# A change to a kernel

A Trainium2 kernel in raw Bass. Each change is traced through the code before it is run; then its result is given, and at the end why.

## The inputs

From the reference program:

~~~python
D_MODEL = 1024
BATCH = 1
SEQ = 256
DEPTH = 2
N_MIXERS = 2
CONV_CHANNELS = D_MODEL
CONV_WIDTH = 31
HEAD_DIM = 64
HEADS_PER_GROUP = 4
DILATION_PAIRS = ((128, 1), (512, 4), (2048, 16))
N_GROUPS = len(DILATION_PAIRS)
N_HEADS = N_GROUPS * HEADS_PER_GROUP
D_ATTN = N_HEADS * HEAD_DIM
N_BUCKETS = 32
REL_MAX_DISTANCE = 2048
D_FF = -(-8 * D_MODEL // (3 * 256)) * 256
EPS = 1e-6
N_CONV_LAYERS = (DEPTH + 1) // 2
N_ATTN_LAYERS = DEPTH // 2
NEG_INF = -1e30
N_EVEN = (DEPTH + 1) // 2
N_ODD = DEPTH // 2
A_HEADS = D_MODEL // (4 * HEAD_DIM)
B_HEADS = D_MODEL // (2 * HEAD_DIM)
IDX_HEADS = 8
IDX_DIM = 64
TOPK_MAX = 256
C_HEADS = D_MODEL // HEAD_DIM
C_KV_HEADS = C_HEADS // 4
WINDOW = 128
FFN_HIDDEN = ((8 * D_MODEL // 3 + 255) // 256) * 256
Q_BLOCK = 128
NORM_EPS = 1e-6
EVEN_COLS = sum(EVEN_SIZES)
ODD_SIZES = (C_HEADS * HEAD_DIM, C_KV_HEADS * HEAD_DIM, C_KV_HEADS * HEAD_DIM)
ODD_COLS = sum(ODD_SIZES)
_drawn_inputs = setup_inputs
def setup_inputs(seed=0):
    out = dict(first_inputs(seed))
    for name, value in second_inputs(seed + 1).items():
        if name != "x":
            out[name + "_2"] = value
    return out
def setup_inputs(seed=0):
    import zlib
    import numpy as np
    out = dict(_drawn_inputs(seed))
    spreads = {}
    factors = {'conv_b_pw1': 4.965,
     'conv_b_dw': 2.94,
     'conv_ln_b': 5.83,
     'conv_b_pw2': 3.888,
     'norm_mix_2': 3.503,
     'norm_ffn_2': 7.197,
     'qn_a_2': 8.0,
     'kn_a_2': 8.0,
     'lam_q1_2': 4.285,
     'lam_k1_2': 3.817,
     'lam_q2_2': 8.0,
     'lam_k2_2': 8.0,
     'subln_a_2': 8.0,
     'qn_b_2': 8.0,
     'kn_b_2': 8.0,
     'qn_c_2': 106.715,
     'kn_c_2': 150.932,
     'sinks_c_2': 200.0}
    for name, (base, spread) in spreads.items():
        noise = np.random.default_rng([zlib.crc32(name.encode()), seed]).standard_normal(out[name].shape)
        drawn = base * np.exp(spread * noise) if base else spread * noise
        out[name] = __import__('jax').numpy.asarray(drawn.astype(out[name].dtype))
    for name, factor in factors.items():
        out[name] = (out[name] * factor).astype(out[name].dtype)
    return out
~~~

## The kernel

This version passes the check below. Parts that the changes do not touch are left out, as marked.

~~~python
from contextlib import ExitStack
import numpy as np
import concourse.bass as bass
from concourse import mybir
F32 = mybir.dt.float32
F32R = mybir.dt.float32r
ALU = mybir.AluOpType
ACT = mybir.ActivationFunctionType
AX = mybir.AxisListType
P = 128
T = 256
D = 1024
KD = 8
KF = 22
EPS = 1e-6
UW = T + 28
TW = T + 64
NB = P + T
NR = 24
NEG = -1e30
BLK = 8
RAW = 5
RING = 6
LOOK = RING - 1
ARAW = 3
N_ADA = 2 * 6 * D // P
ADA_GROUP = 16
VECS = [("nm0", 8), ("nm1", 8), ("nf0", 8), ("nf1", 8), ("fin", 8), ("bp1", 16),
        ("bdw", 8), ("lng", 8), ("lnb", 8), ("bp2", 8), ("nm2", 16), ("nf2", 16), ("adab", 96),
        ("qna", 1), ("kna", 1), ("qnb", 1), ("knb", 1), ("qnc", 1), ("knc", 1), ("sub", 1)]
VCOL = {}
_n = 0
for _name, _w in VECS:
    VCOL[_name] = _n
    _n += _w
NVEC = _n
NROW = 4 * 64 + 16
VEC_FIRST = VCOL["bdw"]
X_PARTS = ((0, 2), (2, 4), (4, 8))
FIRST_BLOCKS = 4
# ... lines 41 to 48 stand in the diff
        self.order = tuple(order or range(kts))
        self.lead = lead
        self.seq = ([(n, kt) for kt in self.order for n in range(lead)]
                    + [(m, kt) for n in range(lead, tiles) if n - 1 not in double
                       for kt in self.order for m in ((n, n + 1) if n in double else (n,))])
PRODUCTS = [
    Product("pw1", 16, KD, 4), Product("pw2", 8, KD, 4),
    Product("gu0", 44, KD, 3, banks=(0, 1, 2, 3, 4, 5)), Product("dn0", 8, KF, 3, banks=(0, 1, 2, 3, 4, 5)),
    Product("mixd", 18, KD, 2, double=(12, 14, 16), banks=(0, 1, 2, 3)),
    Product("outd", 8, 6, 2, (0, 2, 4, 1, 3, 5), banks=(0, 1, 2, 3)),
    Product("gu1", 44, KD, 3, banks=(0, 1, 2, 3, 4, 5)), Product("dn1", 8, KF, 3, banks=(0, 1, 2, 3, 4, 5)),
    Product("mixe", 23, KD, 2, banks=(0, 1, 2)), Product("oute", 8, KD, 3, (0, 1, 4, 5, 2, 6, 3, 7), banks=(0, 1, 2)),
    Product("gu2", 44, KD, 3, banks=(0, 1, 2, 3, 4, 5)), Product("dn2", 8, KF, 3, banks=(0, 1, 2, 3, 4, 5)),
    Product("mixo", 12, KD, 2, banks=(0, 1, 2)), Product("outo", 8, KD, 3, banks=(0, 1, 2)),
    Product("gu3", 44, KD, 3, banks=(0, 1, 2, 3, 4, 5)), Product("dn3", 8, KF, 3, banks=(0, 1, 2, 3, 4, 5)),
]
PROD = {p.name: p for p in PRODUCTS}
def number_products():
    block = slot = mm = 0
    bank_slot, unit_mm = {}, {}
    for p in PRODUCTS:
        p.first_slot, p.block, p.slot, p.bank, p.before, p.tile_mm, p.tile_unit = slot, {}, {}, {}, {}, {}, {}
        for nt in range(p.tiles):
# ... lines 72 to 80 left out
        for nt, kt in p.seq:
# ... lines 82 to 84 left out
        for nt, kt in p.seq:
# ... lines 86 to 180 left out
    def __init__(self, cols_, kind, before=None):
        self.kind = [kind(c) for c in cols_]
        n = dict(before.total) if before else {"query": 0, "key": 0, "value": 0, "plain": 0, "norm": 0, "bank": 0}
        self.no, self.norm, self.bank = [], [], []
# ... lines 185 to 213 left out
BANK7_E = counted(dout=1, sweigh=1)
def item(what, k):
    return ITEMS_E[what[0] + "score", k // 2 if what == "sturn" else k] - 1
class Queue:
    def __init__(self, e):
        self.e, self.had, self.n, self.own = e, {}, {}, None
    def wait_ge(self, sem, value):
        if self.had.get(sem.num, 0) < value:
            self.had[sem.num] = value
            self.e.wait_ge(sem, value)
    def then_inc(self, ins, sem, by=1):
        self.n[sem.num] = self.n.get(sem.num, 0) + by
        self.own = (sem, self.n[sem.num])
        ins.then_inc(sem, by)
    def settle(self):
        self.wait_ge(*self.own)
class Signals:
    def __init__(self, new):
        self.vec, self.vecb, self.k128 = new("vec"), new("vecb"), new("k128")
        self.xs = [new(f"xs{i}") for i in range(len(X_PARTS))]
        self.row, self.kdist, self.wq, self.koh = new("row"), new("kdist"), new("wq"), new("koh")
        self.rel, self.kmask, self.bd, self.out = new("rel"), new("kmask"), new("bd"), new("out")
        self.raw = [new(f"raw{i}") for i in range(RAW)]
        self.ara = [new(f"ara{i}") for i in range(ARAW)]
        self.uw = [new(f"uw{i}") for i in range(3)]
        self.ur = [new(f"ur{i}") for i in range(3)]
        self.tb = [new(f"tb{i}") for i in range(2)]
        self.be = [new(f"be{i}") for i in range(2)]
        self.bo = [new(f"bo{i}") for i in range(3)]
        self.hi, self.lo, self.mm, self.ev = new("hi"), new("lo"), new("mm"), new("ev")
        self.hi0, self.lo0 = new("hi0"), new("lo0")
        self.hh, self.hl = new("hh"), new("hl")
        self.sq, self.sqa, self.tot = new("sq"), new("sqa"), new("tot")
        self.sq2, self.sqa2, self.tot2 = new("sq2"), new("sqa2"), new("tot2")
        self.sd, self.rst, self.twa, self.twb, self.xf = new("sd"), new("rst"), new("twa"), new("twb"), new("xf")
        self.ada, self.crow, self.cond = new("ada"), new("crow"), new("cond")
        self.amod, self.sh, self.gn = new("amod"), new("sh"), new("gn")
        self.silu, self.gm, self.gh, self.gl = new("silu"), new("gm"), new("gh"), new("gl")
        self.nx, self.nhh, self.nhl = new("nx"), new("nhh"), new("nhl")
        self.eps, self.id32, self.uz, self.dg, self.sig, self.u = new("eps"), new("id32"), new("uz"), new("dg"), new("sig"), new("u")
        self.relm, self.bv, self.cvt, self.cva, self.lnp, self.lnv = (
            new("relm"), new("bv"), new("cvt"), new("cva"), new("lnp"), new("lnv"))
        self.lnt, self.lnx, self.lnq, self.lnf, self.lns, self.lnh, self.lnl = (
            new("lnt"), new("lnx"), new("lnq"), new("lnf"), new("lns"), new("lnh"), new("lnl"))
        self.colt, self.colc, self.dsc, self.dmax, self.dex = new("colt"), new("colc"), new("dsc"), new("dmax"), new("dex")
        self.dlog, self.de1, self.dsh, self.dtr, self.dpt = new("dlog"), new("de1"), new("dsh"), new("dtr"), new("dpt")
        self.dwe, self.dhh, self.dhl = new("dwe"), new("dhh"), new("dhl")
        self.qsq, self.bon, self.b5, self.qex = new("qsq"), new("bon"), new("b5"), new("qex")
        self.kr, self.qf, self.kc, self.pl, self.vb = new("kr"), new("qf"), new("kc"), new("pl"), new("vb")
        self.gqk, self.lam, self.lamx, self.iw, self.esc = new("gqk"), new("lam"), new("lamx"), new("iw"), new("esc")
        self.relu, self.sco, self.top, self.sel = new("relu"), new("sco"), new("top"), new("sel")
        self.em, self.ex, self.efa, self.esp = new("em"), new("ex"), new("efa"), new("esp")
        self.etr, self.b6, self.ewe, self.b7 = new("etr"), new("b6"), new("ewe"), new("b7")
        self.dsq, self.dno, self.dln, self.yhh, self.yhl = new("dsq"), new("dno"), new("dln"), new("yhh"), new("yhl")
        self.sk, self.osc, self.om, self.oex, self.ofa = new("sk"), new("osc"), new("om"), new("oex"), new("ofa")
        self.osp, self.otr, self.opt, self.owe, self.ohh, self.ohl = (
            new("osp"), new("otr"), new("opt"), new("owe"), new("ohh"), new("ohl"))
def program(nc, wall, ada, x_in, vec_in, crow_in, wq_in, row_in, rel_in, k128, kdist, koh, kmask, kbias, scratch, uscr, out):
    with ExitStack() as ctx:
        S = Signals(lambda name: ctx.enter_context(nc.semaphore("s_" + name)))
# ... lines 274 to 286 left out
        SQA, SQB = sb("SQA", [P, T]), sb("SQB", [P, T])
        ident, ones, bones = sb("ident", [P, P]), sb("ones", [P, P]), sb("bones", [P, P])
        vec, row = sb("vec", [P, NVEC]), sb("row", [P, NROW])
        MOD, GM, FG = sb("MOD", [P, 96]), sb("GM", [P, 4, 8]), sb("FG", [P, 8])
# ... lines 291 to 299 left out
        bank = [ctx.enter_context(nc.psum_tensor(f"ps{i}", [P, 512], F32)) for i in range(8)]
        with ExitStack() as st:
            U = sb("U", [P, KD, 31 + T], F32, st)
            CV = sb("CV", [P, KD, T], F32, st)
            DG = [sb(f"DG{i}", [P, 32, 32], F32, st) for i in range(3)]
            UR = [sb(f"UR{i}", [P, 4, UW], F32, st) for i in range(3)]
            SQ8 = sb("SQ8", [P, KD, T], F32, st)
            id32, wq = sb("id32", [P, 32], F32, st), sb("wq", [P, KD, 32], F32, st)
# ... lines 308 to 365 left out
        def tensor_program():
            pe = Queue(nc.tensor)
            def product(name, hh, hl, width, ready, after=None, before=None, middle=None, later=None):
                p, tokens = PROD[name], (hh, hl, width, ready)
                for nt, kt in p.seq:
# ... lines 371 to 375 left out
                    u, c = divmod(p.block[nt, kt], BLK)
# ... lines 377 to 406 left out
            def total(i):
                pe.wait_ge(S.k128, 48)
                pe.wait_ge(S.sqa, 6 * (i + 1))
                pe.e.matmul(bank[7][:, 0:T], ones[:, :], SQA[:, :], start=True, stop=False)
                pe.wait_ge(S.sq, 8 * (i + 1))
                pe.then_inc(pe.e.matmul(bank[7][:, 0:T], ones[:, :], SQB[:, :], start=False, stop=True), S.tot)
            def norm_ready(i):
                def ready(kt):
                    pe.wait_ge(S.hl, 8 * i + kt + 1)
                    if i >= 4:
                        pe.wait_ge(S.sh, 2 * (i - 3))
                return ready
            def convolution():
                def taps(j):
                    bk = bank[5 + j % 2]
                    pe.wait_ge(S.dg, j + 1)
                    pe.wait_ge(S.ur[j % 3], 64 * (j // 3 + 1))
                    if j >= 2:
                        pe.wait_ge(S.cva if j - 2 < SHIFT else S.lnx, j - 1)
                    for m in range(8):
                        for r in range(4):
                            ins = pe.e.matmul(bk[32 * r:32 * r + 32, 0:T], DG[j % 3][:, 8 * r + m, :],
                                              UR[j % 3][:, r, 4 * m:4 * m + T], start=(m == 0), stop=(m == 7))
                    pe.then_inc(ins, S.cvt)
# ... lines 431 to 443 stand in the diff
                        pe.wait_ge(S.sd, 1)
# ... lines 445 to 460 stand in the diff
                        pe.then_inc(shift, S.lnt)
                    pe.wait_ge(S.lnq, j + 1)
                    square = over_channels(bank[0], SQ8[:, j, :], j)
                pe.then_inc(square, S.lnt)
                product("pw2", HH[LN_SET], HL[LN_SET], T, lambda kt: pe.wait_ge(S.lnl, kt + 1))
            def feed_forward(f):
                i = FFN_NORM[f]
                def after(nt):
                    if nt == 0 and f not in NORMED:
                        total(i)
                def before(kt):
                    if kt == TOTAL_AT and f in NORMED:
                        total(i)
                other = 1 - NORM_SET[i]
                later = (NORMED[f], HH[other], HL[other], T, lambda kt: pe.wait_ge(S.nhl, normed_tiles(f, kt))) if f in NORMED else None
                product(f"gu{f}", HH[NORM_SET[i]], HL[NORM_SET[i]], T + 2 if f >= 2 else T, norm_ready(i), after, before, None, later)
                product(f"dn{f}", GH, GL, T, lambda kt: pe.wait_ge(S.gl, KF * f + kt + 1))
            def scores(bk, q, k):
                pe.e.matmul(bk[:, 0:128], q[:, 0:128], k[:, 0:128], start=True, stop=True)
                return pe.e.matmul(bk[:, 128:384], q[:, 128:256], k[:, 0:256], start=True, stop=True)
            def turn(bk, s):
# ... lines 482 to 558 left out
            def even():
# ... lines 560 to 570 left out
                def step(what, k):
# ... lines 572 to 606 left out
                    if what == "dnorm":
                        pe.wait_ge(S.b6, BANK6_E[what, k] - 1)
                        pe.wait_ge(S.dsq, k + 1)
                        pe.then_inc(pe.e.matmul(bank[6][:, 0:T], ones[:, :], eTD[:, :], start=True, stop=True), S.dno)
                def slot(s):
                    if s == 1:
                        total(4)
                        pe.wait_ge(S.sqa2, 6)
                        pe.e.matmul(bank[6][:, 0:T], ones[:, :], SQC[:, :], start=True, stop=False)
                        pe.wait_ge(S.sq2, 8)
                        pe.then_inc(pe.e.matmul(bank[6][:, 0:T], ones[:, :], SQD[:, :], start=False, stop=True), S.tot2)
# ... lines 618 to 674 left out
        def scalar_program():
            ac = Queue(nc.scalar)
            made = [0]
            def act(o, i, func, sem, **kw):
                ac.then_inc(ac.e.activation(o, i, func, **kw), sem)
            def load(o, i, sem):
                ac.then_inc(ac.e.dma_start(o, i), sem, 16)
            def highs(upto):
                for v in range(made[0], upto + 1):
# ... lines 684 to 686 left out
                    if v == 0:
                        f = FIRST_BLOCKS * P
                        act(whi[0][:, 0:f], raw[0][:, 0:f], ACT.Copy, S.hi0)
                        act(whi[0][:, f:], raw[0][:, f:], ACT.Copy, S.hi)
                        continue
                    act(whi[v % RING][:, :], raw[v % RAW][:, :], ACT.Copy, S.hi)
# ... lines 693 to 698 left out
            def norm_high(i, nt):
# ... lines 700 to 704 left out
                act(HH[NORM_SET[i]][:, nt, 0:T], X[:, nt, :], ACT.Copy, S.hh, scale=gain(i, nt))
            def square(i, nt):
                streamed(i, nt)
                if nt in (0, KD - 1):
                    ac.wait_ge(S.tot, i)
                    act((SQB if nt else SQA)[:, :], X[:, nt, :], ACT.Square, S.sq)
# ... lines 711 to 714 left out
            def square2(nt):
# ... lines 716 to 720 left out
                act(o[:, :], X[:, nt, :], ACT.Square, S.sq2, scale=V("fin", nt))
            def root(k, src, eps, free, value):
                if free is not None:
                    ac.wait_ge(free, value)
                act(RST[k % 2][:, :], src, ACT.Sqrt, S.sd, bias=eps[:, 0:1], scale=1.0 / D)
# ... lines 726 to 743 left out
                for kt in p.order if before else ():
                    before(kt)
                    highs(min(p.block[0, kt] // BLK + LOOK, N_UNITS - 1))
                for nt in range(p.tiles):
                    highs(split_to(name, nt))
                    if i is not None:
                        if nt == 0:
                            ac.settle()
                            warm()
                        norm_high(i, nt)
                        square(i, nt)
                        if i == 4:
                            square2(nt)
            def inverse_root(o, src, scale):
                ac.wait_ge(S.eps, 2)
                act(o[:, :], src, ACT.Ln, S.sd, bias=epsb[:, 0:1], scale=scale)
                ac.settle()
                act(o[:, :], o[:, :], ACT.Exp, S.rst, scale=-0.5)
            def convolution():
                log_exp()
                ac.wait_ge(S.vec, 16)
                def taps_out(j):
                    ac.wait_ge(S.u, j + 1)
# ... lines 767 to 774 stand in the diff
                        load(UR[j % 3][32 * c:32 * c + 32, :, :], src, S.ur[j % 3])
                def taps(j):
                    ac.wait_ge(S.cvt, j + 1)
                    ac.wait_ge(S.vecb, 16)
                    act(CV[:, j, :], bank[5 + j % 2][:, 0:T], ACT.Identity, S.cva, bias=V("bdw", j))
                for kt in range(KD):
                    norm_high(0, kt)
                    if kt % 2:
                        highs(kt // 2)
                    for m in {3: (0, 1, 2), 5: (3, 4), 7: (5, 6, 7)}.get(kt, ()):
                        square(0, m)
                for nt in range(16):
                    highs(at_first(split_to("pw1", nt), nt))
                    if nt == 0:
                        ac.wait_ge(S.tot, 1)
# ... lines 790 to 812 stand in the diff
                act(SQB[:, :], bank[7][:, 0:T], ACT.Square, S.lnq, scale=1.0 / D)
                ac.wait_ge(S.lnv, 1)
                inverse_root(RST[1], SQA[:, :], 1.0)
                for kt in range(KD):
                    ac.wait_ge(S.lnf, kt + 1)
                    act(SQ8[:, kt, :], CV[:, kt, :], ACT.Silu, S.lns, bias=V("lnb", kt))
                    ac.settle()
                    act(HH[LN_SET][:, kt, 0:T], SQ8[:, kt, :], ACT.Copy, S.lnh)
                residual("pw2", 1)
                ac.wait_ge(S.crow, 16)
                act(cond[:, :], cond[:, :], ACT.Silu, S.cond)
            def feed_forward(f):
                i, name, p = FFN_NORM[f], f"gu{f}", PROD[f"gu{f}"]
                def normed_high(kt):
                    ac.wait_ge(S.nx, normed_tiles(f, kt))
                    ac.wait_ge(S.mm, end_mm(NORMED_PUT[f]))
                    act(HH[1 - NORM_SET[i]][:, kt, 0:T], TX[kt % 4][:, :], ACT.Identity, S.nhh, bias=mod(f - 2, 3, kt))
                for s in range(2 * KF + 2):
                    if s == 0 and f in NORMED:
                        highs(first_unit(name) + LOOK)
                        norm_root(i)
                    if s < 2 * KF:
# ... lines 835 to 841 left out
                    if s % 2 and m >= 1:
# ... lines 843 to 847 left out
                        act(GH[:, m - 1, :], TG[N % 3][:, :], ACT.Copy, S.gh)
# ... lines 849 to 860 left out
            def dilated():
                def step(what, hs):
                    heads = (hs, hs + 4, hs + 8)
                    ST = aST[hs % 2]
                    if what == "exp":
                        ac.wait_ge(S.dmax, 7 * hs + 7)
                        for g in range(3):
                            for i, (a, b) in enumerate(QB):
                                act(aS[hs % 2][:, g, a:b], aS[hs % 2][:, g, a:b], ACT.Exp, S.dex, scale=1.0,
# ... lines 870 to 875 left out
                    if what == "turn":
                        for n in range(3 * hs, 3 * hs + 3):
# ... lines 878 to 880 left out
                            act(aP[n % 6][:, :], bank[6 + n % 2][:, 0:384], ACT.Copy, S.dpt)
                    if what == "weigh":
                        ac.wait_ge(S.mm, end_mm("gu0"))
                        for g, h in enumerate(heads):
                            ac.wait_ge(S.dwe, 3 * hs + max(g, 1) + 1)
                            act(HH[YD_SET][rows64(h), h // 2, 0:T], bank[4 + g // 2][rows64(h), g % 2 * T:g % 2 * T + T],
                                ACT.Copy, S.dhh)
# ... lines 888 to 900 left out
            def project(tiles, name, s, gain, outs):
                k = tiles.kind
                m = (s - 6) // 2
                if s % 2 == 0 and 0 <= m < len(k) and k[m] == "key":
                    ac.wait_ge(S.kr, tiles.no[m] + 1)
                    for rs, o in outs(m):
                        ins = ac.e.activation(o, TM[m % 6][rs, :], ACT.Copy, scale=gain(m)[rs, :])
                    ac.then_inc(ins, S.kc)
                m = (s - 4) // 2
                if s % 2 == 0 and 0 <= m < len(k) and k[m] != "plain":
                    ac.wait_ge(S.bon, tiles.bank[m] + 1)
                    if k[m] == "value":
                        act(outs(m), bank[5][:, 0:T].rearrange("p (a b) -> p a b", a=2), ACT.Copy, S.b5)
                    else:
                        q = TQ[tiles.norm[m] % 3]
                        act(q[:, :], bank[5][:, 0:T], ACT.Ln, S.b5, bias=epsb[:, 0:1], scale=1.0 / 64)
                        ac.settle()
                        act(q[:, :], q[:, :], ACT.Exp, S.qex, scale=-0.5)
# ... lines 919 to 931 left out
            def even():
# ... lines 933 to 943 left out
                def step(what, k):
# ... lines 945 to 947 left out
                    if what == "index":
                        for h in (2 * k, 2 * k + 1):
# ... lines 950 to 952 left out
                            act(eRL[h % 2][:, :], bank[3 + h % 2][:, 0:384], ACT.Relu, S.relu, scale=0.125)
                    if what in ("dexp", "sexp"):
                        j = item(what, k)
                        ac.wait_ge(S.em, 5 * j + 5)
                        for g in range(2):
                            for i, (a, b) in enumerate(QB):
                                act(eS[j % 3][:, g, a:b], eS[j % 3][:, g, a:b], ACT.Exp, S.ex, scale=0.125,
                                    bias=eST[j % 3][:, 1, 2 * g + i:2 * g + i + 1],
                                    accum_out=eST[j % 3][:, 2, 2 * g + i:2 * g + i + 1])
                    if what in ("dturn", "sturn"):
# ... lines 963 to 966 left out
                        act(eP[n % 5][:, :], bank[6][:, 0:384], ACT.Copy, S.b6)
# ... lines 968 to 972 left out
                    if what == "dnorm":
                        ac.wait_ge(S.dno, k + 1)
                        act(eTD[:, :], bank[6][:, 0:T], ACT.Ln, S.b6, bias=epsb[:, 0:1], scale=1.0 / 128)
                        ac.settle()
                        act(eTD[:, :], eTD[:, :], ACT.Exp, S.dln, scale=-0.5)
                    if what == "dout":
                        ac.wait_ge(S.b7, BANK7_E[what, k])
                        act(HH[YE_SET][:, k, 0:T], eOB[k % 2][:, :], ACT.Copy, S.yhh)
                    if what == "sweigh":
                        ac.wait_ge(S.ewe, WEIGHED_E[what, k])
                        act(HH[YE_SET][:, 4 + k, 0:T], bank[7][:, 0:T], ACT.Copy, S.yhh)
                def slot(s):
                    if s % 2 and s < 46:
                        highs(split_to("mixe", s // 2))
                    if s == 1:
                        ac.wait_ge(S.tot, 5)
                        act(TMP[8][:, :], bank[7][:, 0:T], ACT.Copy, S.twa, scale=EPS)
# ... lines 990 to 999 left out
            def odd():
# ... lines 1001 to 1009 left out
                def step(what, hp):
                    if what == "exp":
                        ac.wait_ge(S.om, 7 * hp + 7)
                        ST = oST[hp % 3]
                        for g in range(2):
                            for i, (a, b) in enumerate(QB):
                                act(oS[hp % 3][:, g, a:b], oS[hp % 3][:, g, a:b], ACT.Exp, S.oex, scale=0.125,
                                    bias=ST[:, 1, 2 * g + i:2 * g + i + 1], accum_out=ST[:, 2, 2 * g + i:2 * g + i + 1])
                        act(ST[:, 4, :], ST[:, 4, :], ACT.Exp, S.oex)
                    if what == "turn":
# ... lines 1020 to 1022 left out
                        act(oP[hp % 8][:, :], bank[6][:, 0:384], ACT.Copy, S.opt)
                    if what == "weigh":
                        ac.wait_ge(S.mm, end_mm("gu2"))
                        ac.wait_ge(S.owe, hp + 1)
                        act(HH[YO_SET][:, hp, 0:T], bank[7][:, 0:T], ACT.Copy, S.ohh)
# ... lines 1028 to 1047 left out
        def vector_program():
            dv = Queue(nc.vector)
            made, ada_at = [0], [0]
            def tt(o, a, b, op, sem):
                dv.then_inc(dv.e.tensor_tensor(o, a, b, op), sem)
# ... lines 1053 to 1068 left out
            def lows(upto):
                for v in range(made[0], upto + 1):
                    if v == 0:
                        f = FIRST_BLOCKS * P
                        dv.wait_ge(S.hi0, 1)
                        tt(wlo[0][:, 0:f], raw[0][:, 0:f], whi[0][:, 0:f].bitcast(F32), ALU.subtract, S.lo0)
                        dv.wait_ge(S.hi, 1)
                        tt(wlo[0][:, f:], raw[0][:, f:], whi[0][:, f:].bitcast(F32), ALU.subtract, S.lo)
                        continue
                    dv.wait_ge(S.hi, v + 1)
                    tt(wlo[v % RING][:, :], raw[v % RAW][:, :], whi[v % RING][:, :].bitcast(F32), ALU.subtract, S.lo)
# ... lines 1080 to 1082 left out
            def norm_low(i, nt):
                dv.wait_ge(S.hh, 8 * i + nt + 1)
                stt(HL[NORM_SET[i]][:, nt, 0:T], X[:, nt, :], gain(i, nt), HH[NORM_SET[i]][:, nt, 0:T].bitcast(F32),
                    ALU.mult, ALU.subtract, S.hl)
# ... lines 1087 to 1098 left out
            def shift(i):
                c = {4: 0, 5: 24, 6: 48, 7: 72}[i]
                src = MOD[:, c:c + 8].unsqueeze(2).broadcast_to([P, KD, 2])
# ... lines 1102 to 1104 left out
                dv.then_inc(dv.e.tensor_copy(hh, src), S.sh)
                dv.settle()
                tt(hl, src, hh.bitcast(F32), ALU.subtract, S.sh)
# ... lines 1108 to 1111 left out
            def residual(name, i, scale, op, before=None):
# ... lines 1113 to 1118 left out
                for nt in range(p.tiles):
# ... lines 1120 to 1128 left out
                    if j == 4:
                        dv.wait_ge(S.xf, KD)
                    else:
                        dv.wait_ge(S.hl, 8 * j + nt + 1)
                    stt(X[:, nt, :], ps[:, 0:T], scale(nt), X[:, nt, :], op, ALU.add, S.ev)
                    if i is not None and nt == p.tiles - 1:
                        norm_low(i, nt)
                    if nt == p.tiles - 1:
                        lows(low_to(name, nt))
            def convolution():
                dv.then_inc(dv.e.memset(epsb[:, :], EPS), S.eps)
                dv.then_inc(dv.e.memset(epse[:, :], EPS * EPS), S.eps)
                dv.then_inc(dv.e.memset(U[:, :, 0:30], 0.0), S.uz)
                dv.then_inc(dv.e.memset(U[:, :, 30 + T:31 + T], 0.0), S.uz)
                dv.wait_ge(S.vec, 16)
                for kt in range(KD):
                    norm_low(0, kt)
                    if kt % 2:
                        lows(kt // 2)
                dv.wait_ge(S.k128, 48)
                tt(id32[:, :], ident[:, 0:32], ident[:, 32:64], ALU.add, S.id32)
# ... lines 1150 to 1155 stand in the diff
                        dv.wait_ge(S.relm, 1)
                        dv.wait_ge(S.kmask, 16)
                        tt(bvec[:, :], bank[7][0:12, 0:NB], msk[:, :], ALU.add, S.bv)
                    n, t = nt // 2, TMP[nt % 8]
                    ps = ended("pw1", nt)
                    if nt >= 8:
                        dv.wait_ge(S.u, n - 3)
                    tt(t[:, :], ps[:, 0:T], rooted("pw1")[:, :], ALU.mult, S.ev)
                    if nt % 2:
                        dv.wait_ge(S.sig, n + 1)
# ... lines 1166 to 1181 stand in the diff
                    stt(CV[:, kt, :], bank[5 + kt % 2][:, 0:T], V("bdw", kt), SQB[:, :], ALU.add, ALU.subtract, S.lnx)
                def centred(kt):
                    dv.wait_ge(S.lnt, 2)
                    dv.wait_ge(S.lnx, kt + 1)
                    dv.wait_ge(S.lnq, KD + 1)
                    stt(CV[:, kt, :], bank[7][:, 0:T], -1.0 / D, CV[:, kt, :], ALU.mult, ALU.add, S.lnx)
                dv.wait_ge(S.lnt, 3)
                dv.wait_ge(S.lnq, KD + 1)
                stt(SQA[:, :], bank[0][:, 0:T], 1.0 / D, SQB[:, :], ALU.mult, ALU.subtract, S.lnv)
                for kt in range(3):
                    centred(kt)
                for kt in range(KD + 2):
                    if kt < KD:
                        dv.wait_ge(S.rst, 2)
                        dv.wait_ge(S.lnx, KD + kt + 1)
                        stt(CV[:, kt, :], CV[:, kt, :], V("lng", kt), RST[1][:, :], ALU.mult, ALU.mult, S.lnf)
                    if kt + 3 < KD:
                        centred(kt + 3)
                    if kt >= 2:
                        dv.wait_ge(S.lnh, kt - 1)
                        tt(HL[LN_SET][:, kt - 2, 0:T], SQ8[:, kt - 2, :], HH[LN_SET][:, kt - 2, 0:T].bitcast(F32),
                           ALU.subtract, S.lnl)
                residual("pw2", 1, lambda nt: V("bp2", nt), ALU.add)
            def feed_forward(f, scale):
# ... lines 1206 to 1210 left out
                def normed_low(kt):
                    other = 1 - NORM_SET[i]
                    dv.wait_ge(S.nhh, normed_tiles(f, kt))
                    stt(HL[other][:, kt, 0:T], TX[kt % 4][:, :], mod(f - 2, 3, kt), HH[other][:, kt, 0:T].bitcast(F32),
                        ALU.add, ALU.subtract, S.nhl)
                for s in range(2 * KF + 3):
# ... lines 1217 to 1231 left out
                    if s % 2 == 0 and s >= 4:
# ... lines 1233 to 1235 left out
                        tt(GL[:, m, :], TG[N % 3][:, :], GH[:, m, :].bitcast(F32), ALU.subtract, S.gl)
# ... lines 1237 to 1276 left out
                residual(f"dn{f}", i + 1 if f < 3 else None, scale, ALU.mult)
# ... lines 1278 to 1281 left out
            def dilated():
                def step(what, hs):
# ... lines 1284 to 1299 left out
                    if what == "log":
# ... lines 1301 to 1308 left out
                        tt(by_group(E1), by_group(LSE), GMX.unsqueeze(1).broadcast_to([P, 3, 2]), ALU.subtract, S.dlog)
                    if what == "share":
# ... lines 1311 to 1318 left out
                        tt(by_group(FA), by_group(FA), SUM.unsqueeze(1).broadcast_to([P, 3, 2]), ALU.mult, S.dsh)
# ... lines 1320 to 1323 left out
                    if what == "weigh":
                        for g, h in enumerate(heads):
                            dv.wait_ge(S.dhh, 3 * hs + max(g, 1) + 1)
                            tt(HL[YD_SET][rows64(h), h // 2, 0:T], bank[4 + g // 2][rows64(h), g % 2 * T:g % 2 * T + T],
                               HH[YD_SET][rows64(h), h // 2, 0:T].bitcast(F32), ALU.subtract, S.dhl)
# ... lines 1329 to 1371 left out
            def even():
                def step(what, k):
                    if what == "const":
# ... lines 1375 to 1382 left out
                        tt(sc[:, 4:5], sc[:, 3:4], sc[:, 2:3], ALU.subtract, S.lam)
# ... lines 1384 to 1399 left out
                    if what == "top":
# ... lines 1401 to 1406 left out
                        src, dst = (eSC, eSW) if k % 2 == 0 else (eSW, eSC)
                        dv.settle()
                        for i, (a, b) in enumerate(QB):
                            dv.then_inc(dv.e.max(eM[:, i, :], src[:, a:b]), S.top)
                        dv.settle()
                        for i, (a, b) in enumerate(QB):
                            dv.then_inc(dv.e.match_replace(out=dst[:, a:b], in_to_replace=eM[:, i, :], in_values=src[:, a:b],
# ... lines 1414 to 1454 left out
                    if what == "dout":
# ... lines 1456 to 1461 left out
                        tt(HL[YE_SET][:, k, 0:T], eOB[k % 2][:, :], HH[YE_SET][:, k, 0:T].bitcast(F32), ALU.subtract, S.yhl)
                    if what == "sweigh":
                        dv.wait_ge(S.yhh, YHH_E[what, k])
                        tt(HL[YE_SET][:, 4 + k, 0:T], bank[7][:, 0:T], HH[YE_SET][:, 4 + k, 0:T].bitcast(F32), ALU.subtract, S.b7)
# ... lines 1466 to 1488 left out
            def odd():
                def step(what, hp):
                    s2, ST = oS[hp % 3], oST[hp % 3]
                    M, NM, DEN, FA, SE = (ST[:, i, :] for i in range(5))
                    if what == "const":
# ... lines 1494 to 1496 left out
                        for i in range(2):
                            dv.then_inc(dv.e.tensor_copy(oSK[:, :, i:i + 1], row[:, 256:272].unsqueeze(2)), S.sk)
                    if what == "score":
# ... lines 1500 to 1512 left out
                        tt(SE, sk, M, ALU.subtract, S.om)
# ... lines 1514 to 1518 left out
                    if what == "weigh":
                        dv.wait_ge(S.ohh, hp + 1)
                        tt(HL[YO_SET][:, hp, 0:T], bank[7][:, 0:T], HH[YO_SET][:, hp, 0:T].bitcast(F32), ALU.subtract, S.ohl)
# ... lines 1522 to 1543 left out
        def pool_program():
            po = Queue(nc.gpsimd)
            def tt(o, a, b, op, sem):
                po.then_inc(po.e.tensor_tensor(o, a, b, op), sem)
            def added(i, nt):
                if 0 < nt < KD - 1:
# ... lines 1550 to 1552 left out
                    tt(SQA[:, :], SQA[:, :], TS[m % 2][:, :], ALU.add, S.sqa)
# ... lines 1554 to 1558 left out
                for nt in range(PROD[name].tiles):
                    added(i, nt)
            def factors(s3, FA, sem):
                for i, (a, b) in enumerate(QB):
                    tt(s3[:, 0:2, a:b], s3[:, 0:2, a:b], FA[:, i:4:2].unsqueeze(2).broadcast_to([P, 2, b - a]), ALU.mult, sem)
            def even_step(what, k):
                if what == "sfact":
                    j = item(what, k)
                    po.wait_ge(S.efa, FACT_E[what, k])
                    factors(eS[j % 3], eST[j % 3][:, 3, :], S.esp)
            def odd_step(what, hp):
                if what == "fact":
                    po.wait_ge(S.ofa, 2 * hp + 2)
                    factors(oS[hp % 3], oST[hp % 3][:, 3, :], S.osp)
            for kt in range(KD):
                added(0, kt)
            po.wait_ge(S.tot, 1)
            po.wait_ge(S.cva, 2)
            tt(SQA[:, :], CV[:, 0, :], CV[:, 1, :], ALU.add, S.lnp)
            for kt in range(2, SHIFT):
                po.wait_ge(S.cva, kt + 1)
# ... lines 1580 to 1586 stand in the diff
                po.wait_ge(S.lnq, kt + 1)
                tt(SQ8[:, 0, :], SQ8[:, 0, :], SQ8[:, kt, :], ALU.add, S.lnp)
            residual("pw2", 1)
            residual("dn0", 2)
            residual("outd", 3)
            residual("dn1", 4)
            for x in STEPS_E:
                even_step(*x)
            residual("oute", 5)
            residual("dn2", 6)
            for x in STEPS_O:
                odd_step(*x)
            residual("outo", 7)
        def sync_program():
            sp = Queue(nc.sync)
            loaded, ada_loaded, stepped = [0], [0], [0]
            def load(o, i, sem):
                sp.then_inc(sp.e.dma_start(o, i), sem, 16)
            def load_unit():
                v = loaded[0]
                if v < N_UNITS:
                    if v >= RAW:
                        sp.wait_ge(S.lo, v - RAW + 1)
                    load(raw[v % RAW][:, :], wall[v], S.raw[v % RAW])
                    loaded[0] += 1
            def load_ada():
                v = ada_loaded[0]
                if v < N_ADA:
                    if v >= ARAW:
                        sp.wait_ge(S.ada, v - ARAW + 1)
                    load(araw[v % ARAW][:, :], ada[v], S.ara[v % ARAW])
                    ada_loaded[0] += 1
            def lows(upto):
                for v in range(stepped[0], upto + 1):
                    while loaded[0] <= v + RAW and loaded[0] < N_UNITS:
                        load_unit()
                    for _ in range(ADA_AFTER.get(v, 0)):
                        if not ada_loaded[0]:
                            sp.wait_ge(S.bd, 16)
# ... lines 1626 to 1632 left out
                        yield nt
                        lows(low_to(name, nt))
            def rest(name):
                for nt in range(PROD[name].tiles):
                    lows(low_to(name, nt))
            for i, (a, b) in enumerate(X_PARTS):
                load(X[:, a:b, :], x_in[:, a:b, :], S.xs[i])
                if i == 0:
                    load(vec[:, 0:VEC_FIRST], vec_in[:, 0:VEC_FIRST], S.vec)
                load_unit()
            load(vec[:, VEC_FIRST:], vec_in[:, VEC_FIRST:], S.vecb)
            for o, i in ((ones, 1), (ident, 0), (bones, 2)):
                load(o[:, :], k128[i], S.k128)
            while loaded[0] < RAW:
                load_unit()
            load(row[:, :], row_in, S.row)
            load(wq[:, :, :], wq_in, S.wq)
            load(ohs[:, :], koh, S.koh)
            load(rels[:, :], rel_in, S.rel)
            load(msk[:, :], kmask, S.kmask)
            for nt in tiles("pw1"):
# ... lines 1654 to 1659 stand in the diff
                    load(cond[:, :], crow_in.broadcast_to([P, D]), S.crow)
            rest("gu0")
            rest("dn0")
            def load_tb(hs):
                if hs < 2:
                    sp.wait_ge(S.mm, end_mm("dn0"))
                    sp.wait_ge(S.bd, 16)
                else:
                    sp.wait_ge(S.dmax, 7 * (hs - 2) + 6)
                for g in range(3):
                    for c, n, base in ((0, 128, 255), (128, 256, 127)):
                        src = bass.AP(scratch.tensor, scratch.offset + (4 * g + hs) * NR * NB + base, [[NB - 16, 8], [NB - 1, 16], [1, n]])
                        load(aTB[hs % 2][:, g, c:c + n], src, S.tb[hs % 2])
            load_tb(0)
            load_tb(1)
            for nt in tiles("mixd"):
                for hs in range(2):
                    if ("score", hs) in AFTER_D.get(nt - 1, ()):
                        load_tb(hs + 2)
            rest("outd")
            rest("gu1")
            rest("dn1")
            def load_be(hd):
                if hd < 2:
                    sp.wait_ge(S.mm, end_mm("dn1"))
                else:
                    sp.wait_ge(S.em, EM_E["dscore", hd - 2] - 1)
                load(eBB[hd % 2][:, :], kbias[16 + hd], S.be[hd % 2])
            load_be(0)
            load_be(1)
            load(dist[:, :], kdist[0], S.kdist)
# ... lines 1691 to 1697 left out
            def load_bo(hp):
                if hp < 3:
                    sp.wait_ge(S.mm, end_mm("dn2"))
                else:
                    sp.wait_ge(S.om, 7 * (hp - 3) + 4)
                for g in range(2):
                    load(oBB[hp % 3][:, g, :], kbias[2 * hp + g], S.bo[hp % 3])
# ... lines 1705 to 1713 left out
            for kt in range(KD):
                sp.wait_ge(S.ev, slot_of("dn3", kt) + 1)
                load(out[:, kt, :], X[:, kt, :], S.out)
            sp.wait_ge(S.out, 16 * KD)
# ... lines 1718 to 1754 left out
def kernel(**inputs):
    import concourse.bacc as _bacc
    from concourse.bass_utils import run_bass_kernel_spmd as _run
    I = {k: np.asarray(v) for k, v in inputs.items()}
# ... lines 1759 to 1798 left out
    wq = np.concatenate([I["conv_w_dw"][0], np.zeros((1, D), np.float32)]).reshape(8, 4, KD, 4, 32)
    wq = np.ascontiguousarray(wq.transpose(1, 4, 2, 3, 0)).reshape(P, KD, 32)
    rowv = np.concatenate([I["lam_q1_2"][0], I["lam_k1_2"][0], I["lam_q2_2"][0], I["lam_k2_2"][0], I["sinks_c_2"][0]])
    k128, kdist, koh, kmask, kbias = constants()
    arrays = {
        "wall": wall, "ada": aw, "x_in": np.ascontiguousarray(I["x"][0].T.reshape(KD, P, T).transpose(1, 0, 2)),
        "vec_in": np.ascontiguousarray(vec), "crow_in": np.ascontiguousarray(I["c_2"].reshape(1, D)), "wq_in": wq, "row_in": np.ascontiguousarray(np.broadcast_to(rowv, (P, NROW))),
# ... lines 1806 to 1809 left out
    scratch = nc.dram_tensor("scratch", (12, NR, NB), F32, kind="Internal").ap()
    uscr = nc.dram_tensor("uscr", (KD, P, 31 + T), F32, kind="Internal").ap()
    out = nc.dram_tensor("out", (P, KD, T), F32, kind="ExternalOutput").ap()
    program(nc, *args.values(), scratch, uscr, out)
# ... lines 1814 to 1816 left out
~~~

## The check

Each version is built for the chip and then run in the instruction-level simulator with its race detector on. The run must end, and the outputs must be finite and agree with the reference within bounds. A version can fail by a data race, a semaphore race, a deadlock, NaN or inf, wrong values, a read of memory that it has not written, or a refusal by the build. The simulator fills memory that was never written with NaN and refuses most reads of bytes that still belong to an earlier tile. The race detector takes semaphore waits and drains, with what follows from them, as order. Queue order serves between TensorE's matmuls and transposes, except in the row-tile case below; on another engine it does not order a compute instruction's write after an earlier compute instruction's read, whatever the distance. It also counts as data races, when nothing orders them, two engines on one PSUM bank and 32-partition quadrant, reads included; two matmuls from different row tiles of one tiling mode into one bank and quadrant; and two Pool instructions in which different Q7 cores both read or both write the same 16 partitions, the cores being counted from each operand's start partition. A wait on an engine's compute instruction covers its earlier compute instructions. Most reads of SBUF or PSUM bytes last written under another tensor's name are refused, padding included.

## Change 1, to the kernel above

~~~diff
--- before.py
+++ after.py
@@ -41,8 +41,9 @@
 DILATED = (0, 6, 2, 8, 4, 10, 1, 7, 3, 9, 5, 11, 12, 14, 16, 13, 15, 17)
 EVEN = (17, 18, 19, 20, 22, 21, 4, 0, 16, 12, 8, 5, 1, 13, 9, 6, 2, 14, 7, 3, 15, 10, 11)
 ODD = (8, 0, 1, 2, 10, 3, 9, 4, 5, 6, 7, 11)
-TAPS_AFTER = 6
 SHIFT = 4
+GATHERED = 6
+RINGED = 3
 class Product:
     def __init__(self, name, tiles, kts, lead=0, order=None, double=(), banks=(0, 1, 2, 3, 4)):
         self.name, self.tiles, self.kts, self.double, self.banks = name, tiles, kts, double, banks
@@ -431,13 +432,6 @@
                 def over_channels(bk, t, j):
                     return pe.e.matmul(bk[:, 0:T], ones[:, :], t, start=(j == SHIFT - 1), stop=(j == KD - 1))
                 def after(nt):
-                    if nt == TAPS_AFTER + 2 * SHIFT + 1:
-                        pe.wait_ge(S.bv, 1)
-                        pe.wait_ge(S.lnp, SHIFT - 1)
-                        pe.then_inc(pe.e.matmul(bank[7][:, 0:T], ones[:, :], SQA[:, :], start=True, stop=True), S.lnt)
-                    j, odd_tile = divmod(nt - TAPS_AFTER, 2)
-                    if odd_tile and j >= 0:
-                        taps(j)
                     if nt == 4:
                         pe.wait_ge(S.koh, 16)
                         pe.wait_ge(S.rel, 16)
@@ -445,16 +439,18 @@
                         pe.then_inc(pe.e.matmul(bank[7][0:12, 0:NB], rels[:, :], ohs[:, :], start=True, stop=True), S.relm)
                 product("pw1", HH[NORM_SET[0]], HL[NORM_SET[0]], T, norm_ready(0), after,
                         lambda kt: total(0) if kt == KD - 1 else None)
-                for j in range((16 - TAPS_AFTER) // 2, KD - 1):
+                for j in range(KD):
                     taps(j)
+                    if j == SHIFT:
+                        pe.wait_ge(S.bv, 1)
+                        pe.wait_ge(S.lnp, SHIFT - 1)
+                        pe.then_inc(pe.e.matmul(bank[7][:, 0:T], ones[:, :], SQA[:, :], start=True, stop=True), S.lnt)
                 pe.wait_ge(S.cva, SHIFT + 1)
-                pe.wait_ge(S.lnp, 3 * (SHIFT - 1))
+                pe.wait_ge(S.lnp, SHIFT - 1 + 2 * (GATHERED - 1))
                 over_channels(bank[7], SQA[:, :], SHIFT - 1)
                 pe.wait_ge(S.ev, PROD["pw1"].first_slot + PROD["pw1"].slots)
                 over_channels(bank[0], SQ8[:, 0, :], SHIFT - 1)
-                for j in range(SHIFT, KD):
-                    if j == KD - 2:
-                        taps(KD - 1)
+                for j in range(GATHERED, KD):
                     pe.wait_ge(S.lnx, j + 1)
                     shift = over_channels(bank[7], CV[:, j, :], j)
                     if j == KD - 1:
@@ -767,8 +763,6 @@
                     ac.wait_ge(S.uz, 2)
                     load(uscr[j], U[:, j, :], S.uw[j % 3])
                 def taps_in(j):
-                    if j >= 3:
-                        ac.wait_ge(S.cvt, j - 2)
                     ac.wait_ge(S.uw[j % 3], 16 * (j // 3 + 1))
                     for c in range(4):
                         src = bass.AP(uscr.tensor, uscr.offset + j * P * (31 + T) + c, [[31 + T, 32], [32 * (31 + T), 4], [1, UW]])
@@ -790,23 +784,18 @@
                         inverse_root(RST[0], bank[7][:, 0:T], 1.0 / D)
                     if nt % 2 == 0 and nt:
                         taps_out(nt // 2 - 1)
-                    if nt % 2 and nt > 1:
+                    if nt % 2 and 0 <= nt // 2 - 1 < RINGED:
                         taps_in(nt // 2 - 1)
                     if nt % 2 == 0:
                         ac.wait_ge(S.ev, slot_of("pw1", nt) + 1)
                         act(TMP[nt % 8][:, :], TMP[nt % 8][:, :], ACT.Sigmoid, S.sig, bias=V("bp1", 8 + nt // 2))
-                    j, odd_tile = divmod(nt - TAPS_AFTER, 2)
-                    if odd_tile and 0 <= j < SHIFT:
-                        taps(j)
-                    if nt == TAPS_AFTER + 2 * SHIFT + 1:
-                        ac.wait_ge(S.lnt, 1)
-                        act(SQB[:, :], bank[7][:, 0:T], ACT.Copy, S.cva, scale=1.0 / (SHIFT * P))
-                taps_out(KD - 1)
+                for j in range(SHIFT):
+                    taps(j)
+                ac.wait_ge(S.lnt, 1)
+                act(SQB[:, :], bank[7][:, 0:T], ACT.Copy, S.cva, scale=1.0 / (SHIFT * P))
                 ac.settle()
                 log_exp()
                 for kt in range(KD):
-                    if kt == SHIFT:
-                        taps_in(KD - 1)
                     ac.wait_ge(S.lnx, kt + 1)
                     act(SQ8[:, kt, :], CV[:, kt, :], ACT.Square, S.lnq)
                 ac.wait_ge(S.lnt, 2)
@@ -1150,6 +1139,11 @@
                 for c in (64, 96):
                     dv.settle()
                     tt(id32[:, :], id32[:, :], ident[:, c:c + 32], ALU.add, S.id32)
+                def filters(n):
+                    dv.wait_ge(S.wq, 16)
+                    dv.wait_ge(S.id32, 3)
+                    tt(DG[n % 3][:, :, :], id32[:, :].unsqueeze(1).broadcast_to([P, 32, 32]),
+                       wq[:, n, :].unsqueeze(2).broadcast_to([P, 32, 32]), ALU.mult, S.dg)
                 for nt in range(16):
                     lows(at_first(low_to("pw1", nt), nt))
                     if nt == 5:
@@ -1166,16 +1160,14 @@
                         dv.wait_ge(S.ev, nt + 1)
                         dv.wait_ge(S.uz, 2)
                         stt(U[:, n, 30:30 + T], t[:, :], V("bp1", n), TMP[(nt - 1) % 8][:, :], ALU.add, ALU.mult, S.u)
-                        dv.wait_ge(S.wq, 16)
-                        dv.wait_ge(S.id32, 3)
-                        if nt == 15:
-                            dv.wait_ge(S.cva, SHIFT + 1)
-                            for kt in range(SHIFT):
-                                tt(CV[:, kt, :], CV[:, kt, :], SQB[:, :], ALU.subtract, S.lnx)
-                        if n >= 3:
-                            dv.wait_ge(S.cvt, n - 2)
-                        tt(DG[n % 3][:, :, :], id32[:, :].unsqueeze(1).broadcast_to([P, 32, 32]),
-                           wq[:, n, :].unsqueeze(2).broadcast_to([P, 32, 32]), ALU.mult, S.dg)
+                        if n < RINGED:
+                            filters(n)
+                for n in range(RINGED, KD):
+                    dv.wait_ge(S.cvt, n - RINGED + 1)
+                    filters(n)
+                dv.wait_ge(S.cva, SHIFT + 1)
+                for kt in range(SHIFT):
+                    tt(CV[:, kt, :], CV[:, kt, :], SQB[:, :], ALU.subtract, S.lnx)
                 dv.wait_ge(S.vecb, 16)
                 for kt in range(SHIFT, KD):
                     dv.wait_ge(S.cvt, kt + 1)
@@ -1580,7 +1572,7 @@
                 po.wait_ge(S.lnp, kt - 1)
                 tt(SQA[:, :], SQA[:, :], CV[:, kt, :], ALU.add, S.lnp)
             po.wait_ge(S.lnt, 1)
-            for kt in range(1, SHIFT):
+            for kt in range(1, GATHERED):
                 po.wait_ge(S.lnx, kt + 1)
                 po.wait_ge(S.lnp, SHIFT - 1 + 2 * (kt - 1))
                 tt(SQA[:, :], SQA[:, :] if kt > 1 else CV[:, 0, :], CV[:, kt, :], ALU.add, S.lnp)
@@ -1654,6 +1646,15 @@
                 if nt == 7:
                     sp.wait_ge(S.bv, 1)
                     load(scratch, bvec[:, :].unsqueeze(1).broadcast_to([12, NR, NB]), S.bd)
+            sp.wait_ge(S.u, KD)
+            sp.wait_ge(S.uz, 2)
+            load(uscr[KD - 1], U[:, KD - 1, :], S.uw[(KD - 1) % 3])
+            for j in range(RINGED, KD):
+                sp.wait_ge(S.cvt, j - 2)
+                sp.wait_ge(S.uw[j % 3], 16 * (j // 3 + 1))
+                for c in range(4):
+                    src = bass.AP(uscr.tensor, uscr.offset + j * P * (31 + T) + c, [[31 + T, 32], [32 * (31 + T), 4], [1, UW]])
+                    load(UR[j % 3][32 * c:32 * c + 32, :, :], src, S.ur[j % 3])
             for nt in tiles("pw2"):
                 if nt == 1:
                     sp.wait_ge(S.lnl, KD)
~~~

### Trace

1. The hunks, in order.
 - Constants: `TAPS_AFTER` goes; `GATHERED = 6` and `RINGED = 3` come.
 - PE `after(nt)`: the taps and the mean matmul (bank 7, `S.lnt`) leave the pw1 loop.
 - PE after pw1: all eight taps in one loop, the mean matmul after `taps(4)`, the `lnp` target now uses `GATHERED`, and the tail sums run over j = 6, 7.
 - ACT `taps_in`: the `cvt` wait goes.
 - ACT pw1 loop: `taps_in` only for j < 3; the four evacuations and the SQB copy move after the loop; `taps_out(7)` and `taps_in(7)` go.
 - DVE: `filters(n)` is defined; n < 3 run in the loop, 3..7 after it; the CV subtractions come after those.
 - Pool: sums run over kt = 1..5.
 - SP: the store of `uscr[7]` on `uw[1]`, then the UR loads for j = 3..7.

2. Counts for Pool and PE. Pool adds 3 to `lnp` in the first phase, then two per kt for kt = 1..5, giving 3 + 10 = 13. PE waits for `SHIFT - 1 + 2 * (GATHERED - 1)` = 3 + 10 = 13. The sums cover channels 0..5 and the PE tail covers 6 and 7. `start` holds at j = 3 (the gathered operand) and `stop` at j = 7. Nothing is counted twice.

3. Does the moved PE order deadlock? `taps(0)` to `taps(2)` use DG and UR from the pw1 loop. `taps(3)` needs `dg` 4: `filters(3)` waits `cvt` 1. `taps(4)` waits `cva` 3, which ACT gives after `cvt` 3. The mean matmul waits `lnp` 3, which needs `cva` 4 after `cvt` 4. `taps(5)` waits `cva` 4 and `dg` 6, the latter behind `cvt` 3. `filters(7)` waits `cvt` 5, which is `taps(4)`. DVE then waits `cva` 5 (the SQB copy after `lnt` 1), makes `lnx` 1..4, and makes `lnx` 5 after `cvt` 5. `taps(6)` waits `lnx` 5, and `taps(7)` waits `lnx` 6, which needs `cvt` 6. Every edge points backwards, so there is no cycle.

4. PSUM banks. `taps(j)` overwrites bank 5 + j%2 after the reader of j-2: for j = 2..5 that is `cva` j-1, and for 6 and 7 `lnx` j-1. The bank 7 mean is written after `bv` 1 and read by ACT after `lnt` 1; the later sums wait `cva` 5. Bank 0 waits for all pw1 `ev`. These conflicts are closed.

5. SBUF reuse. DG[n%3] is rewritten after `cvt` n-2, meaning taps n-3 are finished. UR[j%3] is reloaded by SP after `sp.wait_ge(S.cvt, j - 2)`, the same condition. CV[0..3] are overwritten by DVE after `cva` 5, and the chain copy ← `lnt` 1 ← `lnp` 3 puts Pool's reads before it. Pool rewrites SQA after `lnt` 1.

6. The removed `taps_in` block carried a wait besides `cvt`: `ac.wait_ge(S.uw[j % 3], 16 * (j // 3 + 1))`. In the old ACT order, trip nt = 9 ran `taps_in(3)` and waited `uw[0]` ≥ 32. Only at nt = 14 did ACT issue `taps_out(6)`, also on `uw[0]`. Thus store 3 had landed before store 6 could increment. Likewise `taps_in(4)` at nt = 11 waited `uw[1]` ≥ 32 before `taps_out(7)` after the loop.

7. Does anything replace that wait for `uw[0]`? New ACT run: nt = 2 stores 0; nt = 3 runs `taps_in(0)`, waiting `uw[0]` ≥ 16; nt = 8 stores 3; nt = 9 has nt//2-1 = 3, not below `RINGED`, so nothing waits; nt = 14 stores 6. Printed lines before store 6 wait on `S.u`, `S.uz` and `S.ev`. Those come from DVE and PE work that never depends on the landing of `uscr[3]`. So stores 3 and 6 can be in flight together on `uw[0]`. SP at j = 3 then waits `uw[0]` ≥ 32 while up to 48 can arrive: 16 from store 0, and 16 each from 3 and 6.

8. Does sharing the ACT queue order the two stores? The Trainium skill's DMA page says completion is not FIFO per issuing engine, that up to 16 engines finish separately, and that two DMAs in flight on one semaphore can satisfy a wait before the first has landed. Increments from store 6 can therefore help to meet the wait for store 3. The queue does not close it.

9. The case `uw[1]` is plainer. SP issues `load(uscr[KD - 1], U[:, KD - 1, :], S.uw[(KD - 1) % 3])` after `u` ≥ 8 and `uz` ≥ 2 only. Store 4 was issued by ACT at nt = 10 on the same `uw[1]`, and `taps_in(1)` at nt = 5 covered only store 1. SP waits `uw[1]` ≥ 32 for j = 4 after issuing store 7 itself. Stores 1 and 7 alone give 32, from another engine's queue. In this respect SP's `cvt` wait concerns taps, not the landing of store 4.

10. `uw[2]` holds only j = 2 and j = 5. `taps_in(2)` waits 16 at nt = 7 before store 5 at nt = 12, and 32 is then the total, so that one is unambiguous. The `ur` semaphores: loads for j are issued after `cvt` j-2, and `taps(j-3)` had waited the previous `ur` total, so those waits are clean.

11. Weighing: the arithmetic, banks, ring reuse and liveness hold. The fault is that the waits on `uw[0]` and `uw[1]` for j = 3 and j = 4 can be met by the increments of stores 6 and 7. It exists whatever the actual timing, because no ordering edge separates the stores. A consequent unordered read of `uscr[3]` or `uscr[4]` would be the data-race form, but the semaphore comes first. The forecast is a semaphore race at SP's `uw` wait.

Verdict before the run: it fails with a semaphore race (chance of passing: 6 in 100).

### Result

The version failed with a semaphore race.

~~~text
SemaphoreRace: SP (I-16669) waits for semaphore $122 s_uw0 >= 32, which can be met by Activation (I-10951) (incremented it to 32) and also by Activation (I-10981) (incremented it to 48): on hardware the wait may pass after either.
~~~

## Trying a fix

Step 7 found it: `s_uw0 >= 32` is SP's wait for j = 3; the Activation increments to 32 and 48 are stores 3 and 6. Step 9 gives the twin on `uw[1]`, stores 4 and 7. Each later store needs the earlier landing awaited before its issue.

~~~diff
--- before.py
+++ after.py
@@ -762,4 +762,5 @@
                     ac.wait_ge(S.u, j + 1)
                     ac.wait_ge(S.uz, 2)
+                    ac.wait_ge(S.uw[j % 3], 16 * (j // 3))
                     load(uscr[j], U[:, j, :], S.uw[j % 3])
                 def taps_in(j):
@@ -1649,4 +1650,5 @@
             sp.wait_ge(S.u, KD)
             sp.wait_ge(S.uz, 2)
+            sp.wait_ge(S.uw[(KD - 1) % 3], 16 * ((KD - 1) // 3))
             load(uscr[KD - 1], U[:, KD - 1, :], S.uw[(KD - 1) % 3])
             for j in range(RINGED, KD):
~~~

ACT now issues store 6 only after `uw[0]` reaches 32, and SP issues store 7 only after `uw[1]` reaches 32. At most one store per semaphore is then in flight, so 32 and 48 each have one meaning. Both waits rest on stores already issued without need of the waiter, so no cycle arises. `uw[2]` was already ordered. What remains is a second fault hidden by the first, in the moved reads or late loads. Chance of passing: 85 in 100.

The patched version passed the check.

The run confirms that the two added waits leave no reported race, deadlock or wrong value; the patched version was not run on a chip. The patch cures the fault and keeps the late ring loads on SP. It gives up the overlap of store 6 with store 3 and of store 7 with store 4. The `uw[1]` hunk answers a fault that no message named, and no run tested either hunk alone.

## Why change 1 failed

The rule that decides the case is that a wait is ambiguous when an increment it does not count can help to meet it and is ordered neither after the wait nor after the increments it counts. The message reports such a wait, and the Trainium skill's DMA page says that issuing on one queue does not order completion. Before the change, ACT's own wait in `taps_in(3)` stood ahead of its next store on that semaphore.

A chip could be harmed: SP could load `uscr[3]` into UR before all its bytes landed, giving stale taps (not run).

The trace in hindsight. The forecast before the first run was right. Steps 6 and 7 decide it, and step 8 rightly refuses queue order. Step 9's second pair was not reported by a run; the patched version orders it too.

The waits that step 3 counts stand: `taps(4)` on `cva` 3, since `j - 2 < SHIFT` holds for j = 4 and the value is j - 1 = 3; `filters(5)` on `cvt` 5 - 3 + 1 = 3; and `filters(7)` on `cvt` 5, which is `taps(4)`.

To carry over. When a wait moves from the engine that issues DMAs to another engine, check whether it also kept a later DMA on the same semaphore from starting before an earlier one had landed; if so, see that every increment the moved wait does not count is still ordered after that wait or after the increments it counts.
